# A change to a kernel

A Trainium2 kernel in Tile for eight cores. Each change is traced through the code before it is run; then its result is given, and at the end why.

## The inputs

From the reference program:

~~~python
D_MODEL = 1024
BATCH = 1
SEQ = 512
DEPTH = 1
NORM_EPS = 1e-6
D_FF = 2816
ATTN_HEAD_DIM = 64
ATTN_HEADS_PER_GROUP = 4
ATTN_GROUPS = ((128, 1), (512, 4), (2048, 16))
N_ATTN_GROUPS = 3
ATTN_WIDTH = N_ATTN_GROUPS * ATTN_HEADS_PER_GROUP * ATTN_HEAD_DIM
ATTN_OUT_WIDTH = ATTN_HEADS_PER_GROUP * ATTN_HEAD_DIM
ROPE_THETA = 500000.0
ROPE_DIM = ATTN_HEAD_DIM // 4
RWKV_HEAD_DIM = 64
RWKV_WIDTH = D_MODEL
RWKV_HEADS = RWKV_WIDTH // RWKV_HEAD_DIM
DECAY_LORA = 64
ICLR_LORA = 64
GATE_LORA = 160
RWKV_GN_EPS = 64e-5
RWKV_STREAM = 3 * RWKV_WIDTH + DECAY_LORA + ICLR_LORA + GATE_LORA
IN_COLS = 3 * ATTN_WIDTH + RWKV_STREAM + 2 * D_MODEL
kernel_name = 'hybrid_dilated_attn_rwkv7_macaron'
_drawn_inputs = setup_float32
def setup_float32(seed: int = 0) -> dict:
    key = jax.random.key(0)
    ks = iter(jax.random.split(key, 40))
    f32 = jnp.float32
    def nrm(shape, scale):
        return jax.random.normal(next(ks), shape, f32) * scale
    def gain(shape):
        return 1.0 + 0.05 * jax.random.normal(next(ks), shape, f32)
    L, D, F = DEPTH, D_MODEL, D_FF
    RW, H, N = RWKV_WIDTH, RWKV_HEADS, RWKV_HEAD_DIM
    return {
        'x': nrm((BATCH, SEQ, D), 1.0),
        'ffn1_norm': gain((L, D)),
        'ffn1_w_gate': nrm((L, D, F), D ** -0.5),
        'ffn1_w_up': nrm((L, D, F), D ** -0.5),
        'ffn1_w_down': nrm((L, F, D), F ** -0.5),
        'mix_norm': gain((L, D)),
        'w_in': nrm((L, D, IN_COLS), D ** -0.5),
        'gate_bias': nrm((L, 2 * D), 0.1),
        'attn_w_up': nrm((L, ATTN_OUT_WIDTH, D), ATTN_OUT_WIDTH ** -0.5),
        'rwkv_mu': jax.random.uniform(next(ks), (L, RWKV_STREAM), f32),
        'rwkv_w0': jax.random.uniform(next(ks), (L, RW), f32, -6.0, -1.0),
        'rwkv_w2': nrm((L, DECAY_LORA, RW), 0.1 * DECAY_LORA ** -0.5),
        'rwkv_a0': nrm((L, RW), 0.1),
        'rwkv_a2': nrm((L, ICLR_LORA, RW), 0.1 * ICLR_LORA ** -0.5),
        'rwkv_g2': nrm((L, GATE_LORA, RW), GATE_LORA ** -0.5),
        'rwkv_k_k': 0.85 + 0.05 * jax.random.normal(next(ks), (L, RW), f32),
        'rwkv_k_a': gain((L, RW)),
        'rwkv_r_k': nrm((L, H, N), 0.1),
        'rwkv_ln_w': gain((L, RW)),
        'rwkv_ln_b': nrm((L, RW), 0.02),
        'rwkv_w_out': nrm((L, RW, D), RW ** -0.5),
        'w_o': nrm((L, D, D), D ** -0.5),
        'ffn2_norm': gain((L, D)),
        'ffn2_w_gate': nrm((L, D, F), D ** -0.5),
        'ffn2_w_up': nrm((L, D, F), D ** -0.5),
        'ffn2_w_down': nrm((L, F, D), F ** -0.5),
        'final_norm': gain((D,)),
    }
def setup_float32(seed=0):
    import zlib
    import numpy as np
    out = dict(_drawn_inputs(seed))
    spreads = {}
    factors = {'gate_bias': 4.987,
     'rwkv_w2': 8.0,
     'rwkv_a0': 4.375,
     'rwkv_a2': 4.751,
     'rwkv_k_k': 4.424,
     'rwkv_k_a': 3.643,
     'rwkv_ln_w': 4.351,
     'rwkv_ln_b': 8.0,
     'ffn2_norm': 2.961}
    for name, (base, spread) in spreads.items():
        noise = np.random.default_rng([zlib.crc32(name.encode()), seed]).standard_normal(out[name].shape)
        drawn = base * np.exp(spread * noise) if base else spread * noise
        out[name] = jnp.asarray(drawn.astype(out[name].dtype))
    for name, factor in factors.items():
        out[name] = (out[name] * factor).astype(out[name].dtype)
    return out
def setup_inputs():
    return {k: jnp.asarray(v).astype(jnp.bfloat16) for k, v in setup_float32(0).items()}
~~~

## The kernel

This version passes the check below. Parts that the changes do not touch are left out, as marked.

~~~python
import numpy as np
import concourse.bass as bass
from concourse import mybir
FP = mybir.dt.float32
BF = mybir.dt.bfloat16
AF = mybir.ActivationFunctionType
OP = mybir.AluOpType
ALL = ("core_a", "core_b", "hbm")
GROUPS = [list(range(8))]
DBG_NAMES = []
DBG = False
S, D, F = 512, 1024, 2816
# ... lines 13 to 15 left out
EXPM05 = float(np.exp(-0.5))
# ... lines 17 to 33 left out
def _constants():
# ... lines 35 to 67 left out
    inv = 500000.0 ** (-np.arange(half) * (2.0 / 16))
    def rope(pos):
        ang = pos[None, :].astype(np.float64) * inv[:, None]
        c = np.ones((64, len(pos)))
        s = np.zeros((64, len(pos)))
        c[0:8] = c[8:16] = np.cos(ang)
        s[0:8] = s[8:16] = np.sin(ang)
        return np.concatenate([c, c], 0), np.concatenate([s, s], 0)
# ... lines 76 to 80 left out
    for h in range(2):
# ... lines 82 to 84 left out
        for r in (2 * h, 2 * h + 1):
# ... lines 86 to 91 left out
            ms.append(np.where(np.concatenate([m0, m1, m2], 1), 0.0, -1e30))
        percore.append(np.concatenate([c, s] + ms, 1))
    return _bf16(main), offs, _bf16(np.stack(percore))
def kernel(tc, ins, outs):
    nc = tc.nc
    V, A, T, G, SP = nc.vector, nc.scalar, nc.tensor, nc.gpsimd, nc.sync
# ... lines 98 to 103 left out
    LNEXP = "natural_log_exp_and_others"
    def dbg(name, ap):
        if DBG:
            t = nc.dram_tensor("dbg_" + name, list(ap.shape), ap.dtype)
            DBG_NAMES.append("dbg_" + name)
            SP.dma_start(out=t[tuple(slice(None) for _ in ap.shape)], in_=ap)
    ET = mybir.EngineType
    def after(inst, *others, sync=False):
        cls = mybir.DependencyClass.Sync if sync else mybir.DependencyClass.NoSync
        for o in others:
            tc.add_manual_dep(inst.ins, o.ins.name, mybir.DependencyInfo(cls, mybir.DependencyReason.SCHED_ONLY), reason="order")
        return inst
    from contextlib import ExitStack
    with ExitStack() as es:
        sb = es.enter_context(tc.sbuf_pool(name="sb", bufs=1))
        wk = es.enter_context(tc.sbuf_pool(name="wk", bufs=2))
        ps = es.enter_context(tc.psum_pool(name="ps", bufs=1))
        pcur = [sb]
        def st(shape, dt, name, tag=None, pool=None):
            return (pool or pcur[0]).tile(shape, dt, name=name, tag=tag or name)
        def scope(name):
            return tc.sbuf_pool(name=name, bufs=1, reuse_waits="tile")
        def pj(shape=(128, 512), dt=FP):
            return ps.tile(list(shape), dt, name="pj", tag="pj", bufs=3)
        def pkk(shape=(128, 512), dt=FP):
            return ps.tile(list(shape), dt, name="pkk", tag="pkk", bufs=1)
        def ph(H, shape=(128, 512), dt=FP):
            return ps.tile(list(shape), dt, name=f"ph{H}", tag=f"ph{H}", bufs=2)
        pid = SP.partition_id()
        pidg = G.partition_id()
# ... lines 134 to 139 stand in the diff
        xn = st([128, 4, 1024], BF, "xn", pool=p1p)
        idb = st([128, 256], BF, "idb")
        A.dma_start(out=idb[:], in_=cid_d[:, :])
        ident = idb[:, 0:128]
        blk = idb[:, 128:256]
        grow = st([8, 128], BF, "grow", pool=p1p)
        A.dma_start(out=grow[:], in_=ins["ffn1_norm"][0].rearrange("(a b) -> a b", a=8))
# ... lines 147 to 152 left out
        SP.dma_start(out=xo[:], in_=xf.rearrange("(n p) d -> p n d", p=128)[:, :, bass.ds(pid * 128, 128)])
        vrow = st([32, 128], BF, "vrow")
        vidx = {}
        G.memset(vrow[:], 0.0)
        def vload(names, ap, n=128):
            i = len(vidx)
            for q, nm in enumerate(names):
                vidx[nm] = i + q
            G.dma_start(out=vrow[i:i + len(names), 0:n], in_=ap)
        for nm in ("mix_norm", "rwkv_w0", "rwkv_a0", "rwkv_k_k", "rwkv_k_a", "rwkv_ln_w", "rwkv_ln_b", "ffn2_norm"):
# ... lines 163 to 165 left out
        vload(["mu_r", "mu_k", "mu_v"], mu3[:, bass.ds(pidg * 128, 128)])
        vload(["gbA", "gbR"], ins["gate_bias"][0].rearrange("(a b) -> a b", a=2)[:, bass.ds(pidg * 128, 128)])
        vload(["mu_l0", "mu_l1"], ins["rwkv_mu"][0, 3072:3328].rearrange("(a b) -> a b", a=2))
        vload(["mu_l2"], ins["rwkv_mu"][0:1, 3328:3360], 32)
        def load_down(name, src, pool, deps=None):
            w = st([128, 3, 8, 128], BF, name, pool=pool)
            v = src.rearrange("(r f) d -> f r d", r=8)
            for i, (o, n) in enumerate(PIECES):
# ... lines 174 to 183 left out
        w_lora = st([128, 8, 288], BF, "w_lora")
        SP.dma_start(out=w_lora[:], in_=win[:, :, C_L:C_L + 288])
        w_rkv = st([128, 3, 8, 128], BF, "w_rkv")
        SP.dma_start(out=w_rkv[:, 0], in_=win[:, :, bass.ds(pid * 128 + C_K, 128)])
        def mm(out, lhsT, rhs, start=True, stop=True):
            return T.matmul(out, lhsT=lhsT, rhs=rhs, start=start, stop=stop)
        eps = st([128, 4], FP, "eps")
        for i, e in enumerate((EPS, GN_EPS, 4 * EPS, 10.0 * float(np.log(2.0)))):
            V.memset(eps[:, i:i + 1], e)
        def rsqrt(out, in_, ei, scale=1.0):
# ... lines 194 to 196 left out
        def coll(bufs, sems):
            return tc.collective(replica_groups=GROUPS, shared_outs=bufs, sems=sems)
        def send(cc, sem, out, in_, pat=PAT):
            inc = cc.remote_dma_broadcast_einops(out, in_, remote_sem=sem, repeat=pat)
            cc.wait_inc(sem, inc, acquire=[out])
# ... lines 202 to 232 left out
        def ffn_hidden(cc, sems, halls, h, wgu, rsb, tag, first, mid=None):
            sit = iter(sems)
# ... lines 235 to 265 left out
        def send_ss(cc, sem, x, ssall, n=512):
            sq = wk.tile([128, 512], BF, name="sq", tag="sq")
# ... lines 268 to 274 left out
            send(cc, sem, ssall, sso[:, 0:n], "R p f -> S (R p) f")
            return last
        def token_rs(ssall, out, n=512):
            pb = ph(0)
            mm(pb[:, 0:n], ones16[:], ssall[:, 0:n])
            t = wk.tile([128, 512], FP, name="lnrs", tag="f32", bufs=2)
            a = A.activation(t[:, 0:n], pb[:, 0:n], AF.Ln, bias=eps[:, 0:1])
            return pb, (a, A.activation(out, t[:, 0:n], AF.Exp, scale=-0.5))
        xall = st([128, 8, 512], BF, "xall")
        ssall = st([8, 512], BF, "ssall")
# ... lines 285 to 288 left out
        vd = st([128, 8], FP, "vd")
        def vc(name, n=128):
            i = vidx[name]
            return vec[0:n, i:i + 1]
        with coll([h[:] for h in halls] + [xall[:], ssall[:]], 7) as cc:
            silu1 = ffn_hidden(cc, cc.sems, halls, h1, wgu1, rsb1, "a", True, mid=token_scales)
            for i, c0 in ((1, C_R), (2, C_V)):
                after(SP.dma_start(out=w_rkv[:, i], in_=win[:, :, bass.ds(pid * 128 + c0, 128)]), ffn_hidden.last, sync=True)
            xoT = st([128, 512], BF, "xoT", pool=p1p)
            tp = ph(1, [128, 4, 128], BF)
# ... lines 299 to 301 left out
            vps = ph(1, [128, 32], BF)
            T.transpose(vps[:], vrow[:], ident[0:32, 0:32])
            V.tensor_copy(vec[:], vps[:])
            for i, nm in enumerate(("rwkv_w0", "rwkv_a0", "rwkv_k_a")):
                V.tensor_scalar(vd[:, i:i + 1], vc(nm), 0.5, None, OP.mult)
            V.tensor_scalar(vd[:, 3:4], vc("rwkv_k_a"), -0.5, 1.0, OP.mult, OP.add)
            V.tensor_scalar(vd[:, 4:5], vc("gbA"), 0.5, None, OP.mult)
            V.tensor_scalar(vd[:, 5:6], vc("gbR"), 0.5, None, OP.mult)
            V.tensor_scalar(vd[:, 6:7], vc("mix_norm"), 0.5, None, OP.mult)
            V.tensor_scalar(vd[:, 7:8], vc("ffn2_norm"), 0.5, None, OP.mult)
            xog = st([128, 512], FP, "xog", pool=p1p)
            V.tensor_scalar(xog[:], xoT[:], vc("mix_norm"), None, OP.mult)
            om = st([128, 8], FP, "om", pool=sb)
            for i, nm in enumerate(("mu_r", "mu_v", "mu_l1", "mu_l2", "mu_l0", "mu_k")):
                V.tensor_scalar(om[:, i:i + 1], vc(nm), -1.0, 1.0, OP.mult, OP.add)
            pds = [ph(0, [128, 256]) for _ in range(2)]
# ... lines 318 to 323 left out
            tl1 = after(A.preload_act_table_set(LNEXP), silu1)
            for H in range(2):
                hs = slice(H * 256, (H + 1) * 256)
                f = [lambda: V.scalar_tensor_tensor(xg[:, hs], pds[H][:], vd[:, 6:7], xog[:, hs], OP.mult, OP.add),
                     lambda: V.scalar_tensor_tensor(x1[:, hs], pds[H][:], 0.5, xoT[:, hs], OP.mult, OP.add)]
                for g_ in f if H == 0 else f[::-1]:
                    g_()
                send(cc, cc.sems[4 + H], xall[:, :, hs], xg[:, hs])
            dbg("x1", x1[:])
            ssi = send_ss(cc, cc.sems[6], x1, ssall[:])
        def late(out, in_):
            after(SP.dma_start(out=out, in_=in_), ssi, sync=True)
# ... lines 336 to 342 stand in the diff
                late(w_at[:, :, sl, :], win[:, :, bass.ds(j_sp * 64 + part * 768 + g * 256, 64)])
        slots = list(enumerate(((1, 0), (2, 0), (0, 1), (0, 2), (1, 1), (1, 2), (2, 1), (2, 2), (0, 0))))
        load_at(slots[:2])
        late(cm[:], cmain_d[:, :])
        load_at(slots[2:])
        w_g = st([128, 2, 8, 128], BF, "w_g")
        for i in range(2):
            late(w_g[:, i], win[:, :, bass.ds(pid * 128 + C_G + i * 1024, 128)])
# ... lines 351 to 353 left out
        cpc = st([128, pc_np.shape[2]], BF, "cpc")
        late(cpc[:], cpc_d[bass.ds(half_sp, 1), :, :].rearrange("a p f -> (a p) f"))
# ... lines 356 to 362 left out
        late(gfin[:], ins["final_norm"][:].unsqueeze(0).broadcast_to([128, 128]))
        wgu2 = st([128, 8, 2 * FC], BF, "wgu2")
        late(wgu2[:, :, 0:FC], ins["ffn2_w_gate"][0].rearrange("(k p) f -> p k f", p=128))
        late(wgu2[:, :, FC:2 * FC], ins["ffn2_w_up"][0].rearrange("(k p) f -> p k f", p=128))
        wd2 = load_down("wd2", ins["ffn2_w_down"][0], sb, [ssi])
# ... lines 368 to 380 stand in the diff
        def proj(wfn, n=128, rhs=None, out=None, src=None):
            p = pj() if out is None else out
            for k in range(8):
                mm(p[0:n, :] if out is None else p, wfn(k), src[:, k, :] if rhs is None else rhs(k), k == 0, k == 7)
            return p
        def shift_post(ab, name):
            V.tensor_tensor(ab, ab, rsbh[:].unsqueeze(1).broadcast_to([128, 2, 512]), OP.mult)
            o = st([128, 512], BF, name)
            V.tensor_copy(o[:, 0:1], ab[:, 0, 0:1])
            V.tensor_tensor(o[:, 1:512], ab[:, 0, 1:512], ab[:, 1, 0:511], OP.add)
            return o
        def shift_norm(p, mu, omc, n, name):
            t1 = wk.tile([128, 512], BF, name="t1", tag="d", bufs=2)
            A.activation(t1[0:n, :], p[0:n, :], AF.Copy, scale=omc)
            o = st([128, 512], BF, name)
            V.tensor_copy(o[0:n, 0:1], t1[0:n, 0:1])
            V.scalar_tensor_tensor(o[0:n, 1:512], p[0:n, 0:511], mu, t1[0:n, 1:512], OP.mult, OP.add)
            return o
        c3 = lambda ap: ap.rearrange("p (m i) -> p m i", i=64)
        rmask = st([128, 8, 64], BF, "rmask")
        G.memset(rmask[:], 1.0)
        G.memset(rmask[:, :, 0:1], 0.0)
# ... lines 403 to 409 stand in the diff
        G.tensor_scalar(blkr[:], blk, vc("r_k"), None, OP.mult)
        tha = st([128, 512], BF, "tha")
        cs = st([128, 512], FP, "cs")
        kn = st([128, 512], BF, "kn")
        e2 = st([128, 512], BF, "e2")
        pc = st([128, 8], FP, "pc")
        at = st([128, 512], BF, "at")
        bt = st([128, 512], BF, "bt")
        kf = st([128, 512], BF, "kf")
        rt = st([128, 512], BF, "rt")
        kt = st([128, 512], BF, "kt")
        def raw(p, wfn, H):
            for k in range(8):
                r = mm(p[:, H * 256:(H + 1) * 256], wfn(k), xall[:, k, H * 256:(H + 1) * 256], k == 0, k == 7)
            return r
        def pre(i, part, p, H, col, eng):
            hs = slice(0, 512) if H is None else slice(H * 256, (H + 1) * 256)
            if eng is A:
                A.activation(abs_[i][:, part, hs], p[:, hs], AF.Copy, scale=col)
            else:
                V.tensor_scalar(abs_[i][:, part, hs], p[:, hs], col, None, OP.mult)
# ... lines 431 to 526 stand in the diff
            return ap.rearrange("p n h i -> p (n h) i")
        big, bigK, nat, ATs, cur, aoff, az, Wt = [{} for _ in range(8)]
        def tk(H, n, c):
            o = H * 256 + n * 128 + c * 64
# ... lines 531 to 533 left out
        def stage_A(H):
            B = st([128, 2, 2, 2, 64], BF, f"big{H}")
            ATc = st([128, 2, 2, 64], BF, f"ATc{H}")
            T0 = st([128, 2, 2, 2, 64], BF, f"T0{H}")
            ps_ = [ph(H, [128, 2, 2, 64]) for _ in range(2)]
            for h in range(2):
                for n in range(2):
                    for c in range(2):
                        t = tk(H, n, c)
                        mm(ps_[h][HS[c], n, 0, :], at[HS[h], t], bt[HS[h], t])
                        mm(ps_[h][HS[c], n, 1, :], bt[HS[h], t], at[HS[h], t])
            return lambda: mask_A(H, B, ATc, T0, ps_)
        def mask_A(H, B, ATc, T0, ps_):
# ... lines 547 to 550 left out
            V.tensor_tensor(f4(T0[:, 1]), f4(ATc[:]), b4("eye64"), OP.add)
            ATs[H] = ATc
            cur[H] = T0
        def stage_off(H, s):
            aoff[H, s] = st([128, 2, 2, 64], BF, f"aoff{H}{s}")
            G.tensor_tensor(f4(aoff[H, s][:]), big[H][:, :, :, 1, :].rearrange("p n h i -> p (n h) i"), b4(f"mk{s}"), OP.mult)
        def item_K(H, h):
# ... lines 558 to 560 left out
            for n in range(2):
                for c in range(2):
                    t = tk(H, n, c)
                    mm(p[HS[c], n, 0, :], kt[HS[h], t], at[HS[h], t])
                    mm(p[HS[c], n, 1, :], kt[HS[h], t], rt[HS[h], t])
                    mm(p[HS[c], n, 2, :], bt[HS[h], t], rt[HS[h], t])
            V.tensor_tensor(bigK[H][:, :, h].rearrange("p n a i -> p n (a i)"), p[:].rearrange("p n a i -> p n (a i)"), b4c("mkr", 0, 192), OP.mult)
        def item_N(H):
            N_ = st([128, 4, 2, 128], BF, f"nat{H}")
            p = pkk([128, 4, 2, 128], BF)
            for q, src in enumerate((bt, kt, vz, at)):
# ... lines 572 to 625 left out
        def stage_M(H):
            W, N_ = Wt[H], nat[H]
            for c in range(2):
# ... lines 629 to 634 left out
                V.tensor_tensor(par(MT, H, c), p[:, 0], b4("eye64", 2), OP.add)
                pcv = pc[:].rearrange("p (H n c) -> p H n c", H=2, c=2)[:, H, :, c]
                V.tensor_tensor(par(Np, H, c), p[:, 1], pcv.unsqueeze(2).broadcast_to([128, 2, 64]), OP.mult)
        def stage_G(H, c):
            W, N_ = Wt[H], nat[H]
            p = pkk([128, 2, 2, 64])
            for n in range(2):
                for h in range(2):
                    mm(p[HS[h], 0, n, :], W[HS[c], 0, n, h, :], bigK[H][HS[c], n, h, 2, :])
                    mm(p[HS[h], 1, n, :], W[HS[c], 1, n, h, :], bigK[H][HS[c], n, h, 2, :], True, False)
                    mm(p[HS[h], 1, n, :], N_[HS[c], 2, n, HS[h]], bigK[H][HS[c], n, h, 1, :], False, True)
            V.tensor_tensor(par(GT, H, c), p[:, 0], rt[:].rearrange("p (H n c i) -> p H n c i", H=2, c=2, i=64)[:, H, :, c, :], OP.add)
            A.copy(par(Y12, H, c), p[:, 1])
        def state(m):
            if m == 0:
                V.tensor_copy(Sst[:, 1, :], Np[:, 0, :])
                return
            p = ph(m // 4, [128, 64])
            for h in range(2):
                mm(p[HS[h], :], MT[HS[h], m, :], Sst[HS[h], m, :])
            V.scalar_tensor_tensor(Sst[:, m + 1, :], p[:], pc[:, m:m + 1], Np[:, m, :], OP.mult, OP.add)
        orw = st([128, 512], BF, "orw")
        fillers = []
        def stage_Y(H):
            hs = HB[H]
            Yb = st([128, 4, 64], BF, f"Yb{H}")
            p = ph(H, [128, 4, 64])
            for q in range(4):
                m = H * 4 + q
                if m:
                    for h in range(2):
                        mm(p[HS[h], q, :], Sst[HS[h], m, :], GT[HS[h], m, :])
            q0 = 1 if H == 0 else 0
            V.tensor_tensor(Yb[:, q0:4], p[:, q0:4], Y12[:, H * 4 + q0:H * 4 + 4], OP.add)
            if H == 0:
                V.tensor_copy(Yb[:, 0], Y12[:, 0])
            yield
            pce = ph(H, [128, 256])
            mm(pce[:], K("cen"), Yb[:].rearrange("p m i -> p (m i)"))
            ysq = wk.tile([128, 256], BF, name="ysq", tag="ysq")
            A.activation(ysq[:], pce[:], AF.Square)
            yield
            pvv = ph(H, [128, 256])
            mm(pvv[:], K("blkm"), ysq[:])
            rst = wk.tile([128, 256], FP, name="rst", tag="rst")
# ... lines 680 to 694 stand in the diff
        qk = st([128, 2, 256], BF, "qk")
        v12 = st([128, 256], BF, "v12")
        q0 = st([64, 256], BF, "q0")
        qkr = st([128, 512], BF, "qkr")
        q0r = st([64, 256], BF, "q0r")
# ... lines 700 to 734 stand in the diff
            p = pj()
            mm(p[0:n, 0:N], K("perm")[0:n, 0:n], x)
            t = wk.tile([128, 512], BF, name="rp", tag="rp")
            V.tensor_tensor(v(t[0:n, 0:N]), v(p[0:n, 0:N]), sin, OP.mult)
# ... lines 739 to 771 stand in the diff
            nm = [wk.tile([128, 8], FP, name="nm", tag="nm") for _ in range(2)]
            for rr in range(2):
                qs = slice(rr * 128, (rr + 1) * 128)
                s1r = s1[:, rr * 256:(rr + 1) * 256]
                mm(s1r, ident, amask(rr)[:, 512:768], True, False)
                for g in range(2):
                    mm(s1r[:, g * 128:(g + 1) * 128], qz[:, g, qs], qkr[:, 256 + rr * 128:256 + (rr + 1) * 128], False, g == 1)
                mm(s0[rr][:], ident, amask(rr)[:, 0:512], True, False)
                mm(s0[rr][:], q0r[:, qs], k0r[:], False, True)
                V.reduce_max(nm[rr][:, 1:2], s1r, axis=mybir.AxisListType.X)
                yield
                V.reduce_max(nm[rr][:, 0:1], s0[rr][:], axis=mybir.AxisListType.X)
                yield
            prs = []
            for rr in range(2):
                n_ = nm[rr]
                pr = wk.tile([128, 768], BF, name="pr", tag="pr")
                prs.append(pr)
                V.tensor_tensor(n_[:, 2:3], n_[:, 0:1], n_[:, 1:2], OP.max)
                V.tensor_scalar(n_[:, 2:3], n_[:, 2:3], -0.125, None, OP.mult)
                for q, (s_, o, w) in enumerate(((s0[rr][:], 0, 512), (s1[:, rr * 256:(rr + 1) * 256], 512, 256))):
                    A.activation(pr[:, o:o + w], s_, AF.Exp, scale=0.125, bias=n_[:, 2:3], accum_out=n_[:, 3 + q:4 + q])
                yield
            pps, prTs = [], []
            for rr in range(2):
                n_ = nm[rr]
                V.tensor_tensor(n_[:, 5:6], n_[:, 3:4], n_[:, 4:5], OP.add)
                V.reciprocal(n_[:, 6:7], n_[:, 5:6])
                V.tensor_scalar(prs[rr][:], prs[rr][:], n_[:, 6:7], None, OP.mult)
                yield
                pp = pj([128, 6, 128], BF)
                for t in range(6):
                    T.transpose(pp[:, t, :], prs[rr][:, t * 128:(t + 1) * 128], ident)
                prT = wk.tile([128, 6, 128], BF, name="prT", tag="prT")
                A.copy(prT[:], pp[:])
                prTs.append(prT)
            yield
            for rr in range(2):
                qs = slice(rr * 128, (rr + 1) * 128)
                pat = pj([64, 128])
                for t in range(6):
                    lv = v0n[:, t, :] if t < 4 else v12n[:, rr, (t - 4) * 64:(t - 3) * 64]
                    mm(pat[:], lv, prTs[rr][:, t, :], t == 0, t == 5)
                V.tensor_copy(ato[:, qs], pat[:])
                yield
            while "cc" not in done:
# ... lines 818 to 838 stand in the diff
            mm(pg2[:], g2[0:32, 1, :], zls[1][0:32, :], False, True)
            A.copy(gg[:], pg2[:])
            yield
# ... lines 842 to 847 stand in the diff
        def fill(us, q=True):
            if q:
                next(sz_, None)
                next(sq_, None)
            credit[0] += us
            while credit[0] > 0:
                c = next(sp_, None)
                if c is None:
# ... lines 856 to 877 stand in the diff
        none = lambda: None
        jobs = iter([job_rk, lambda: item_K(0, 0), lambda: item_K(0, 1), lambda: item_K(1, 0), lambda: item_K(1, 1),
                     none, lambda: item_N(0), lambda: item_N(1), lambda: item_Z(0), lambda: item_Z(1)])
        for q, sr in enumerate(SS):
# ... lines 882 to 949 stand in the diff
        for hh in range(2):
            for jj in range(4):
                mm(pya[:, hh * 256:(hh + 1) * 256], w_up[:, jj, :], atall[:, 2 * jj + hh, :], jj == 0, jj == 3)
        mA = st([128, 512], BF, "mA")
        V.scalar_tensor_tensor(
            mA[:].rearrange("p (l q) -> p q l", q=4), gates[0][:].rearrange("p (l q) -> p q l", q=4), 1.0,
            pya[:].rearrange("p (q l) -> p q l", q=4), OP.add, OP.mult)
        mg = st([128, 512], BF, "mg")
        for H in range(2):
            hs = slice(H * 256, (H + 1) * 256)
            pyr = ph(H, [128, 256])
            for k in range(8):
                mm(pyr[:], w_out[:, k, :], oall[:, k, hs], k == 0, k == 7)
            mR = wk.tile([128, 256], BF, name="mR", tag="mR")
            V.scalar_tensor_tensor(mR[:], gates[1][:, hs], 1.0, pyr[:], OP.add, OP.mult)
            V.tensor_tensor(mg[:, hs], mA[:, hs], mR[:], OP.add)
            send(cc, sems[3 + H], mall[:, :, hs], mg[:, hs])
        A.preload_act_table_set(LNEXP)
        pxs = []
        for H in range(2):
            px = ph(H, [128, 256])
            for k in range(8):
                mm(px[:], w_o[:, k, :], mall[:, k, HB[H]], k == 0, k == 7)
            pxs.append(px)
        for H in range(2):
            hs = HB[H]
            V.scalar_tensor_tensor(x2g[:, hs], pxs[H][:], vd[:, 7:8], x1h[:, hs], OP.mult, OP.add)
            send(cc, sems[5 + H], x2all[:, :, hs], x2g[:, hs])
            V.scalar_tensor_tensor(x2[:, hs], pxs[H][:], 0.5, x1[:, hs], OP.mult, OP.add)
            send_ss(cc, sems[7 + H], x2[:, hs], ss2all[H][:], 256)
        dbg("x2", x2[:])
        A.copy(x2b[:], x2[:])
        cc2.__exit__(None, None, None)
        pmx.__exit__(None, None, None)
        p2 = scope("p2")
        pcur[0] = p2p = p2.__enter__()
        halls = [st([128, 8, 512], BF, f"hallb{i}") for i in range(3)]
        fall = st([128, 8, 4, 129], BF, "fall")
        cc3 = coll([h[:] for h in halls] + [fall[:]], 7)
        cc = cc3.__enter__()
        sems = list(cc.sems)
        rs_i = iter(range(2))
        def token_scales2():
            H = next(rs_i)
            token_rs(ss2all[H], rsb2[:, H * 256:(H + 1) * 256], 256)
            if H == 1:
                A.preload_act_table_set("silu_and_others")
        if True:
            hid2 = ffn_hidden(cc, sems, halls, x2all, wgu2, rsb2, "b", False, mid=token_scales2)
# ... lines 999 to 1010 left out
        for t in range(4):
# ... lines 1012 to 1017 left out
            if t % 2:
                send(cc, sems[5 + t // 2], fall[:, :, t - 1:t + 1, :], fin[:, t - 1:t + 1, :], "R p t f -> S p R t f")
# ... lines 1020 to 1031 left out
~~~

## The check

Each version is built for the chip and then run in the instruction-level simulator with its race detector on. The run must end, and the outputs must be finite and agree with the reference within bounds. A version can fail by a data race, a semaphore race, a deadlock, NaN or inf, wrong values, a read of memory that it has not written, or a refusal by the build. The simulator fills memory that was never written with NaN and refuses most reads of bytes that still belong to an earlier tile. Tile gives a tile its slot at its first write; tiles of one tag take their slots in the order in which the code first writes them, while other ready work may be reordered; a deadlock over slots is found when the kernel is built. The race detector takes semaphore waits and drains, with what follows from them, as order. Queue order serves between TensorE's matmuls and transposes, except in the row-tile case below; on another engine it does not order a compute instruction's write after an earlier compute instruction's read, whatever the distance. It also counts as data races, when nothing orders them, two engines on one PSUM bank and 32-partition quadrant, reads included; two matmuls from different row tiles of one tiling mode into one bank and quadrant; and two Pool instructions in which different Q7 cores both read or both write the same 16 partitions, the cores being counted from each operand's start partition. A wait on an engine's compute instruction covers its earlier compute instructions. Most reads of SBUF or PSUM bytes last written under another tensor's name are refused, padding included.

## Change 1, to the kernel above

~~~diff
--- before.py
+++ after.py
@@ -134,6 +134,7 @@
         half_sp = SP.snap(pid % 2)
         j_sp = SP.snap(pid // 2)
         half_t = T.snap(T.partition_id() % 2)
+        half_g = G.snap(pidg % 2)
         p1 = scope("p1")
         p1p = p1.__enter__()
         xf = ins["x"].rearrange("b s d -> (b s) d")
@@ -336,7 +337,6 @@
         w2 = st([128, 128], BF, "w2")
         late(w2[0:64, :], ins["rwkv_w2"][0])
         late(w2[64:128, :], ins["rwkv_a2"][0])
-        w_g = st([128, 2, 8, 128], BF, "w_g")
         w_at = st([128, 8, 9, 64], BF, "w_at")
         def load_at(sls):
             for sl, (part, g) in sls:
@@ -368,13 +368,13 @@
         x2 = st([128, 512], FP, "x2")
         x2b = st([128, 512], BF, "x2b")
         x2g = st([128, 512], BF, "x2g")
-        x2all = st([128, 8, 512], BF, "x2all")
+        x2all = xall
+        mall = st([128, 8, 512], BF, "mall")
         ss2all = [st([8, 256], BF, f"ss2all{q}") for q in range(2)]
         rsb2 = st([128, 512], FP, "rsb2")
         p1.__exit__(None, None, None)
         pmx = scope("pmx")
         pcur[0] = pmx.__enter__()
-        mall = xall
         atall = st([64, 8, 256], BF, "atall")
         oall = st([128, 8, 512], BF, "oall")
         rsbh = st([128, 512], BF, "rsbh")
@@ -403,7 +403,6 @@
         e1 = st([128, 8, 65], BF, "e1")
         G.memset(e1[:, :, 0:1], 1.0)
         abs_ = [oall[:, 2 * i:2 * i + 2, :] for i in range(4)]
-        xh = x2all
         qz = st([128, 2, 256], BF, "qz")
         G.memset(qz[:], 0.0)
         blkr = st([128, 128], BF, "blkr")
@@ -431,96 +430,106 @@
         WL, WK, WR, WV = (lambda k: w_lora[:, k, 0:128]), (lambda k: w_rkv[:, 0, k, :]), (lambda k: w_rkv[:, 1, k, :]), (lambda k: w_rkv[:, 2, k, :])
         ml, mk_, mr, mv = vc("mu_l0"), vc("mu_k"), vc("mu_r"), vc("mu_v")
         ol, ok_, or_, ov = om[:, 4:5], om[:, 5:6], om[:, 0:1], om[:, 1:2]
-        def xnorm(e, k):
-            e.tensor_tensor(xh[:, k, :], xall[:, k, :], rsbh[:], OP.mult)
         mae = tc.manual_schedule(engines={ET.Activation, ET.DVE, ET.Pool})
         mae.__enter__()
         HB = (slice(0, 256), slice(256, 512))
-        p_l, p_k = pj(), pj()
-        raw(p_l, WL, 0)
-        pre(0, 0, p_l, 0, ol, A)
-        pre(0, 1, p_l, 0, ml, A)
-        raw(p_k, WK, 0)
-        pre(1, 0, p_k, 0, ok_, A)
-        pre(1, 1, p_k, 0, mk_, V)
-        pb, _ = token_rs(ssall, rsbh[:])
-        raw(p_l, WL, 1)
-        pre(0, 0, p_l, 1, ol, V)
-        pre(0, 1, p_l, 1, ml, V)
-        A.preload_act_table_set("exp_and_others")
-        zl0 = shift_post(abs_[0], "zl0")
-        for k in (2, 3, 4, 5, 6, 7):
-            xnorm(G, k)
-        raw(p_k, WK, 1)
-        pre(1, 0, p_k, 1, ok_, A)
-        pre(1, 1, p_k, 1, mk_, V)
-        A.activation(zl0[0:64, :], zl0[0:64, :], AF.Tanh)
-        p_r = pj()
-        raw(p_r, WR, 0)
-        raw(p_r, WR, 1)
-        pre(2, 0, p_r, None, or_, A)
-        kz = shift_post(abs_[1], "kz")
-        pu_ = ph(0)
-        mm(pu_[:], w2[0:64, :], zl0[0:64, :])
-        thw = wk.tile([128, 512], FP, name="thw", tag="f32", bufs=2)
-        A.activation(thw[:], pu_[:], AF.Tanh, scale=0.5, bias=vd[:, 0:1])
-        pa_ = ph(1)
-        mm(pa_[:], w2[64:128, :], zl0[64:128, :])
-        A.activation(tha[:], pa_[:], AF.Tanh, scale=0.5, bias=vd[:, 1:2])
-        A.preload_act_table_set(LNEXP)
-        pre(2, 1, p_r, None, mr, A)
         rz = st([128, 512], BF, "rz")
         vz = st([128, 512], BF, "vz")
+        cosp, sinp = cpc[:, 0:256], cpc[:, 256:512]
+        rsq = st([128, 256], BF, "rsq")
+        cosr = st([128, 256], BF, "cosr")
+        sinr = st([128, 256], BF, "sinr")
+        def zs(p, z, H):
+            hs = HB[H]
+            V.tensor_tensor(z[:, hs], p[:, hs], rsbh[:, hs], OP.mult)
+        def mix(z, o, omc, mu, H):
+            a = wk.tile([128, 256], BF, name="mxa", tag="mxa")
+            hs = HB[H]
+            V.tensor_scalar(a[:], z[:, hs], omc, None, OP.mult)
+            if H == 0:
+                V.tensor_copy(o[:, 0:1], a[:, 0:1])
+                V.scalar_tensor_tensor(o[:, 1:256], z[:, 0:255], mu, a[:, 1:256], OP.mult, OP.add)
+            else:
+                V.scalar_tensor_tensor(o[:, hs], z[:, 255:511], mu, a[:], OP.mult, OP.add)
         def r_mult(i, H, e):
             ab = abs_[i][:, :, HB[H]]
             e.tensor_tensor(ab, ab, rsbh[:, HB[H]].unsqueeze(1).broadcast_to([128, 2, 256]), OP.mult)
         def r_add(i, o, e):
             e.tensor_copy(o[:, 0:1], abs_[i][:, 0, 0:1])
             e.tensor_tensor(o[:, 1:512], abs_[i][:, 0, 1:512], abs_[i][:, 1, 0:511], OP.add)
+        zl0 = st([128, 512], BF, "zl0")
+        kz = st([128, 512], BF, "kz")
+        zr = [wk.tile([128, 512], BF, name="zr", tag="zr") for _ in range(2)]
+        p_l, p_k, p_r = pj(), pj(), pj()
+        raw(p_l, WL, 0)
+        raw(p_k, WK, 0)
+        token_rs(ssall, rsbh[:])
+        A.preload_act_table_set("exp_and_others")
+        raw(p_l, WL, 1)
+        zs(p_l, zr[0], 0)
+        mix(zr[0], zl0, ol, ml, 0)
+        raw(p_k, WK, 1)
+        zs(p_l, zr[0], 1)
+        mix(zr[0], zl0, ol, ml, 1)
+        A.activation(zl0[0:64, :], zl0[0:64, :], AF.Tanh)
+        raw(p_r, WR, 0)
+        pu_ = ph(0)
+        mm(pu_[:], w2[0:64, :], zl0[0:64, :])
+        pa_ = ph(1)
+        mm(pa_[:], w2[64:128, :], zl0[64:128, :])
+        thw = wk.tile([128, 512], FP, name="thw", tag="f32", bufs=2)
+        A.activation(thw[:], pu_[:], AF.Tanh, scale=0.5, bias=vd[:, 0:1])
+        A.activation(tha[:], pa_[:], AF.Tanh, scale=0.5, bias=vd[:, 1:2])
+        A.preload_act_table_set(LNEXP)
+        rsv = rsbh[:].rearrange("p (l r) -> p l r", r=4)[:, :, bass.ds(half_g * 2, 2)].rearrange("p l r -> p r l")
+        G.tensor_copy(rsq[:].rearrange("p (r l) -> p r l", r=2), rsv)
+        G.tensor_tensor(cosr[:], cosp, rsq[:], OP.mult)
+        G.tensor_tensor(sinr[:], sinp, rsq[:], OP.mult)
         for H in range(2):
-            r_mult(2, H, G)
-        r_add(2, rz, G)
+            zs(p_k, zr[1], H)
+            mix(zr[1], kz, ok_, mk_, H)
+        raw(p_r, WR, 1)
         kk = wk.tile([128, 512], BF, name="kk", tag="kk", bufs=1)
+        ksq = wk.tile([128, 512], BF, name="ksq", tag="sq")
         V.tensor_scalar(kk[:], kz[:], vc("rwkv_k_k"), None, OP.mult)
-        ksq = wk.tile([128, 512], BF, name="ksq", tag="sq")
         V.tensor_tensor(ksq[:], kk[:], kk[:], OP.mult)
+        lw = wk.tile([128, 512], FP, name="lw", tag="f32", bufs=2)
+        V.tensor_scalar(lw[:], thw[:], 1.0, -0.5 * EXPM05, OP.add, OP.mult)
+        rm = rmask[:].rearrange("p a b -> p (a b)")
+        def scan(H):
+            V.tensor_tensor_scan(cs[:, HB[H]], rm[:, HB[H]], lw[:, HB[H]], 0.0, OP.mult, OP.add)
         p_v = pj()
         raw(p_v, WV, 0)
         pk = ph(0)
         mm(pk[:], blk, ksq[:])
         raw(p_v, WV, 1)
-        lw = wk.tile([128, 512], FP, name="lw", tag="f32", bufs=2)
-        V.tensor_scalar(lw[:], thw[:], 1.0, -0.5 * EXPM05, OP.add, OP.mult)
-        rm = rmask[:].rearrange("p a b -> p (a b)")
-        def scan(H):
-            V.tensor_tensor_scan(cs[:, HB[H]], rm[:, HB[H]], lw[:, HB[H]], 0.0, OP.mult, OP.add)
+        pre(2, 0, p_r, None, or_, A)
+        pre(2, 1, p_r, None, mr, A)
+        for H in range(2):
+            r_mult(2, H, G)
+        r_add(2, rz, G)
+        inv = wk.tile([128, 512], FP, name="inv", tag="inv", bufs=1)
+        invh = wk.tile([128, 512], BF, name="invh", tag="d", bufs=2)
+        nak = wk.tile([128, 512], BF, name="nak", tag="d", bufs=2)
         scan(0)
-        inv = wk.tile([128, 512], FP, name="inv", tag="inv", bufs=1)
         V.tensor_scalar(inv[:], pk[:], 1e-24, None, OP.max)
+        for H in range(2):
+            A.activation(inv[:, HB[H]], inv[:, HB[H]], AF.Ln, scale=float(2.0 ** 20))
+            A.activation(invh[:, HB[H]], inv[:, HB[H]], AF.Exp, scale=-0.5, bias=eps[:, 3:4])
+            A.activation(e1[:, 4 * H:4 * H + 4, 1:65], c3(cs[:, HB[H]]), AF.Exp)
+            A.activation(e2[:, HB[H]], cs[:, HB[H]], AF.Exp, scale=-1.0)
         scan(1)
-        A.activation(inv[:], inv[:], AF.Ln, scale=float(2.0 ** 20))
-        invh = wk.tile([128, 512], BF, name="invh", tag="d", bufs=2)
-        A.activation(invh[:], inv[:], AF.Exp, scale=-0.5, bias=eps[:, 3:4])
-        nak = wk.tile([128, 512], BF, name="nak", tag="d", bufs=2)
+        A.activation(pc[:], c3(cs[:])[:, :, 63], AF.Exp)
         V.tensor_scalar(nak[:], tha[:], -0.5, -0.5, OP.mult, OP.add)
         V.tensor_scalar(kf[:], tha[:], vd[:, 2:3], vd[:, 3:4], OP.mult, OP.add)
-        V.tensor_tensor(kf[:], kf[:], kz[:], OP.mult)
-        xnorm(V, 0)
-        V.tensor_tensor(kn[:], kk[:], invh[:], OP.mult)
-        xnorm(V, 1)
-        V.tensor_tensor(nak[:], nak[:], kn[:], OP.mult)
         for H in range(2):
-            A.activation(e1[:, 4 * H:4 * H + 4, 1:65], c3(cs[:, HB[H]]), AF.Exp)
-            A.activation(e2[:, HB[H]], cs[:, HB[H]], AF.Exp, scale=-1.0)
-        A.activation(pc[:], c3(cs[:])[:, :, 63], AF.Exp)
+            hs = HB[H]
+            V.tensor_tensor(kn[:, hs], kk[:, hs], invh[:, hs], OP.mult)
+            V.tensor_tensor(nak[:, hs], nak[:, hs], kn[:, hs], OP.mult)
+            V.tensor_tensor(c3(at[:, hs]), c3(kn[:, hs]), e1[:, 4 * H:4 * H + 4, 0:64], OP.mult)
+            V.tensor_tensor(bt[:, hs], nak[:, hs], e2[:, hs], OP.mult)
         pre(3, 0, p_v, None, ov, A)
         pre(3, 1, p_v, None, mv, A)
-        A.preload_act_table_set("exp_and_others")
-        def decayed(H):
-            V.tensor_tensor(c3(at[:, HB[H]]), c3(kn[:, HB[H]]), e1[:, 4 * H:4 * H + 4, 0:64], OP.mult)
-            V.tensor_tensor(bt[:, HB[H]], nak[:, HB[H]], e2[:, HB[H]], OP.mult)
-        decayed(0)
-        decayed(1)
         def b4(name, n=4, w=64):
             return K(name).unsqueeze(1).broadcast_to([128, n, w])
         def f4(ap):
@@ -680,15 +689,15 @@
             rsqrt(rst[:], pvv[:], 1)
             yield
             yn = wk.tile([128, 256], BF, name="yn", tag="yn")
-            V.tensor_tensor(yn[:], pce[:], rst[:], OP.mult)
-            V.scalar_tensor_tensor(yn[:], yn[:], vc("rwkv_ln_w"), bon[:, hs], OP.mult, OP.add)
-            V.scalar_tensor_tensor(orw[:, hs], yn[:], vc("rwkv_ln_b"), gg[:, hs], OP.add, OP.mult)
+            V.scalar_tensor_tensor(yn[:], pce[:], vc("rwkv_ln_w"), rst[:], OP.mult, OP.mult)
+            V.tensor_tensor(yn[:], yn[:], bon[:, hs], OP.add)
+            V.tensor_tensor(orw[:, hs], yn[:], gg[:, hs], OP.mult)
             send(cc, sems[H], oall[:, :, hs], orw[:, hs])
         bon = st([128, 512], BF, "bon")
         gg = st([128, 512], BF, "gg")
         ato = st([64, 256], BF, "ato")
         def projg(out, wfn, rhs):
-            for q, k in enumerate((2, 3, 4, 5, 6, 7, 0, 1)):
+            for q, k in enumerate(range(8)):
                 mm(out, wfn(k), rhs(k), q == 0, q == 7)
                 yield out.shape[-1] * 0.00052
         kv0 = st([128, 512], BF, "kv0")
@@ -700,35 +709,42 @@
         k0r = st([64, 512], BF, "k0r")
         v0n = st([128, 4, 64], BF, "v0n")
         v12n = st([128, 2, 128], BF, "v12n")
-        cosp, sinp = cpc[:, 0:256], cpc[:, 256:512]
         amask = lambda rr: cpc[:, 512 + rr * 768:512 + (rr + 1) * 768]
-        xv = xh[:].rearrange("p k (l r) -> p k l r", r=4)
+        xv = xall[:].rearrange("p k (l r) -> p k l r", r=4)
         done = set()
         zls = {}
         def stream_p():
-            xhr = lambda k: xh[:, k, :]
+            xhr = lambda k: xall[:, k, :]
             xqr = lambda k: xv[:, k, :, bass.ds(half_t * 2, 2)].rearrange("p l r -> p r l")
             wsl = lambda a, b: (lambda k: w_at[:, k, a:b, :].rearrange("p a b -> p (a b)"))
+            for i, (n, nm_, c0) in enumerate(((128, "mu_l1", 128), (32, "mu_l2", 256))):
+                pz = pj()
+                yield from projg(pz[0:n, :], lambda k: w_lora[:, k, c0:c0 + n], xhr)
+                zn = wk.tile([128, 512], BF, name="zn", tag="zr")
+                V.tensor_tensor(zn[0:n, :], pz[0:n, :], rsbh[0:n, :], OP.mult)
+                t1 = wk.tile([128, 512], BF, name="t1", tag="d", bufs=2)
+                A.activation(t1[0:n, :], zn[0:n, :], AF.Copy, scale=om[0:n, 2 + i:3 + i])
+                yield 0.0
+                o = st([128, 512], BF, f"zl{i + 1}")
+                V.tensor_copy(o[0:n, 0:1], t1[0:n, 0:1])
+                V.scalar_tensor_tensor(o[0:n, 1:512], zn[0:n, 0:511], vc(nm_, n), t1[0:n, 1:512], OP.mult, OP.add)
+                zls[i] = o
+            done.add("zl")
             pkv = pj()
             yield from projg(pkv[:], wsl(0, 2), xhr)
-            A.copy(kv0[:], pkv[:])
+            V.tensor_tensor(kv0[:], pkv[:], rsbh[:], OP.mult)
+            done.add("kv0")
             pqk = pj()
             yield from projg(pqk[:, 0:256], wsl(2, 4), xqr)
             yield from projg(pqk[:, 256:512], wsl(4, 6), xqr)
             A.copy(qk[:].rearrange("p a b -> p (a b)"), pqk[:])
+            done.add("qk")
             pqv = pj()
             yield from projg(pqv[:, 0:256], wsl(6, 8), xqr)
             yield from projg(pqv[0:64, 256:512], wsl(8, 9), xqr)
-            A.copy(v12[:], pqv[:, 0:256])
-            A.copy(q0[:], pqv[0:64, 256:512])
+            V.tensor_tensor(v12[:], pqv[:, 0:256], rsq[:], OP.mult)
+            V.tensor_copy(q0[:], pqv[0:64, 256:512])
             done.add("qkv")
-            for i, (n, nm_, c0) in enumerate(((128, "mu_l1", 128), (32, "mu_l2", 256))):
-                pz = pj()
-                if i:
-                    done.add("zl2")
-                yield from projg(pz[0:n, :], lambda k: w_lora[:, k, c0:c0 + n], xhr)
-                zls[i] = shift_norm(pz, vc(nm_, n), om[0:n, 2 + i:3 + i], n, f"zl{i + 1}")
-            done.add("zl")
         def rope(x, xo_, n, N, cos, sin, two):
             v = (lambda ap: ap.rearrange("p (a b) -> p a b", a=2)) if two else (lambda ap: ap)
             G.tensor_tensor(v(xo_), v(x), cos, OP.mult)
@@ -739,33 +755,40 @@
             yield
             V.tensor_tensor(xo_, xo_, t[0:n, 0:N], OP.add)
         def stream_q():
-            while "qkv" not in done:
-                yield
-            yield
             two = lambda ap: ap.unsqueeze(1).broadcast_to([128, 2, 256])
-            r1 = rope(qk[:].rearrange("p a b -> p (a b)"), qkr[:], 128, 512, two(cosp), two(sinp), True)
-            r2 = rope(q0[:], q0r[:], 64, 256, cosp[0:64], sinp[0:64], False)
+            r1 = rope(qk[:].rearrange("p a b -> p (a b)"), qkr[:], 128, 512, two(cosr[:]), two(sinr[:]), True)
+            r2 = rope(q0[:], q0r[:], 64, 256, cosr[0:64], sinr[0:64], False)
             r3 = rope(kv0[0:64, :], k0r[:], 64, 512, K("cosn")[0:64], K("sinn")[0:64], False)
-            next(r1)
-            yield
-            next(r2)
+            while "kv0" not in done:
+                yield
+            yield
+            next(r3)
+            yield
             pv = pj([128, 4, 64], BF)
             for t in range(4):
                 T.transpose(pv[:, t, :], kv0[64:128, t * 128:(t + 1) * 128], ident[64:128, 64:128])
             A.copy(v0n[:], pv[:])
+            next(r3, None)
+            while "qk" not in done:
+                yield
+            yield
+            next(r1)
+            yield
             next(r1, None)
             for g in range(2):
                 G.tensor_copy(qz[HS[g], g, :], qkr[HS[g], 0:256])
-            yield
-            next(r3)
+            while "qkv" not in done:
+                yield
+            yield
+            next(r2)
+            yield
             pv = pj([128, 2, 128], BF)
             for t in range(2):
                 T.transpose(pv[:, t, :], v12[:, t * 128:(t + 1) * 128], ident)
             A.copy(v12n[:], pv[:])
             next(r2, None)
             yield
-            next(r3, None)
-            while "zl2" not in done:
+            while "gn" not in done:
                 yield
             s1 = pj()
             s0 = [pj(), pkk()]
@@ -818,21 +841,24 @@
                 yield
             send(cc, sems[2], atall[:], ato[:])
             done.add("att")
-        A_tables = []
         def stream_z():
             while "zl" not in done:
                 yield
             yield
+            ez = [wk.tile([128, 512], FP, name="ez", tag="f32", bufs=2) for _ in range(2)]
             for i, n in enumerate((128, 32)):
                 z = zls[i]
-                A.activation(z[0:n, :], z[0:n, :], AF.Tanh, scale=0.5)
-            A_tables.append(1)
+                A.activation(ez[i][0:n, :], z[0:n, :], AF.Exp, scale=-1.0)
+            while "rz" not in done:
+                yield
             rk = wk.tile([128, 512], BF, name="rk", tag="rk", bufs=1)
             G.tensor_tensor(rk[:], rz[:], kf[:], OP.mult)
             yield
             for i, n in enumerate((128, 32)):
                 z = zls[i]
-                V.tensor_scalar(z[0:n, :], z[0:n, :], 0.5, 0.5, OP.mult, OP.add)
+                V.tensor_scalar(ez[i][0:n, :], ez[i][0:n, :], 1.0, None, OP.add)
+                with nc.allow_low_precision(reason="sigmoid in bf16, no sums"):
+                    V.reciprocal(z[0:n, :], ez[i][0:n, :])
             yield
             pg2 = pj()
             mm(pg2[:], g2[:, 0, :], zls[0][:], True, False)
@@ -842,6 +868,7 @@
             pbn = pj()
             mm(pbn[:], blkr[:], rk[:])
             V.tensor_tensor(bon[:], pbn[:], vz[:], OP.mult)
+            V.tensor_scalar(bon[:], bon[:], vc("rwkv_ln_b"), None, OP.add)
             done.add("z")
         sp_, sq_, sz_ = stream_p(), stream_q(), stream_z()
         credit = [0.0]
@@ -856,22 +883,24 @@
                     credit[0] = 0.0
                     break
                 credit[0] -= c
-        fill(1.6)
-        mA0, mA1 = stage_A(0), stage_A(1)
+        mA0 = stage_A(0)
+        fill(0.3)
+        mA1 = stage_A(1)
         mA0()
         stage_off(0, 4)
+        V.tensor_tensor(kf[:], kf[:], kz[:], OP.mult)
         SS = (1, 4, 8, 16, 32)
-        fill(0.6)
+        fill(0.3)
         X0 = round_X(0, 1)
         mA1()
+        stage_off(1, 4)
         r_mult(3, 0, G)
-        stage_off(1, 4)
         r_mult(3, 1, G)
         stage_off(0, 8)
         r_add(3, vz, G)
         for H, s_ in ((1, 8), (0, 16), (1, 16), (0, 32), (1, 32)):
             stage_off(H, s_)
-        fill(0.5)
+        done.add("rz")
         def job_rk():
             V.tensor_tensor(c3(rt[:]), c3(rz[:]), e1[:, :, 1:65], OP.mult)
             V.tensor_tensor(kt[:], kf[:], e2[:], OP.mult)
@@ -882,68 +911,71 @@
             round_T(0, sr, X0)
             X1 = round_X(1, sr)
             next(jobs)()
-            fill(0.5)
+            fill(0.45)
             if q < 4:
                 X0 = round_X(0, SS[q + 1])
             else:
                 stage_W(0)
             round_T(1, sr, X1)
             next(jobs)()
-            fill(0.5)
+            fill(0.45)
+        cc2 = coll([oall[:], mall[:], atall[:], x2all[:], ss2all[0][:], ss2all[1][:]], 9)
+        cc = cc2.__enter__()
+        sems = list(cc.sems)
+        done.add("cc")
         stage_M(0)
         state(0)
-        fill(0.2)
+        fill(0.3)
         state(1)
         stage_W(1)
         fill(0.3)
         state(2)
         stage_M(1)
-        fill(0.2)
+        fill(0.3)
+        stage_G(0, 0)
         state(3)
-        stage_G(0, 0)
-        fill(0.2)
+        fill(0.3)
+        stage_G(0, 1)
         state(4)
-        stage_G(0, 1)
-        fill(0.2)
-        state(5)
-        stage_G(1, 0)
-        fill(0.3)
-        state(6)
-        stage_G(1, 1)
         y0 = stage_Y(0)
         next(y0)
         fill(0.3)
-        y1 = stage_Y(1)
-        next(y1)
+        stage_G(1, 0)
+        state(5)
         next(y0)
         fill(0.3)
+        stage_G(1, 1)
+        state(6)
+        next(y0)
+        fill(0.2)
+        y1 = stage_Y(1)
         next(y1)
         while "z" not in done:
             fill(0.4)
-        cc2 = coll([oall[:], mall[:], atall[:], x2all[:], ss2all[0][:], ss2all[1][:]], 9)
-        cc = cc2.__enter__()
-        sems = list(cc.sems)
-        done.add("cc")
-        A.preload_act_table_set(LNEXP)
-        next(y0)
+        next(y0, None)
+        fill(0.2)
         next(y1)
-        next(y0, None)
+        fill(0.2)
+        next(y1)
         next(y1, None)
+        done.add("gn")
+        while "qkv" not in done:
+            fill(0.5)
         gates = []
         for i in range(2):
             pgt = ph(i)
             for k in range(8):
-                mm(pgt[:], w_g[:, i, k, :], xh[:, k, :], k == 0, k == 7)
+                mm(pgt[:], w_g[:, i, k, :], xall[:, k, :], k == 0, k == 7)
                 if k % 4 == 3:
                     next(sq_, None)
-            gates.append(pgt)
+            gt = st([128, 512], BF, f"gate{i}")
+            V.tensor_tensor(gt[:], pgt[:], rsbh[:], OP.mult)
+            gates.append(gt)
         while "att" not in done:
-            next(sq_, None)
+            fill(0.5)
         A.preload_act_table_set("exp_and_others")
         for i in range(2):
-            gt = st([128, 512], BF, f"gate{i}")
-            A.activation(gt[:], gates[i][:], AF.Tanh, scale=0.5, bias=vd[:, 4 + i:5 + i])
-            gates[i] = gt
+            A.activation(gates[i][:], gates[i][:], AF.Tanh, scale=0.5, bias=vd[:, 4 + i:5 + i])
         x1h = st([128, 512], FP, "x1h")
         V.tensor_scalar(x1h[:], x1[:], vc("ffn2_norm"), None, OP.mult)
         pya = pj()
~~~

### Trace

1. The hunks in order.
 - `half_g` is a new Pool register.
 - `w_g`'s early allocation goes; a left-in line later already allocates `w_g`.
 - `x2all = xall`, and `mall` becomes its own `sb` tile.
 - `xh` goes.
 - The opening is rewritten with `zs`, `mix`, `zr`, `rsq`, `cosr`, `sinr`, and in-place halves of `inv`.
 - The stage_Y tail is reordered, with `rwkv_ln_b` folded into `bon`.
 - stream_p, stream_q and stream_z are reordered with new `done` keys.
 - `cc2` opens earlier.
 - The gates are scaled by `rsbh`.

2. Algebra of the raw projections. Before, `xh = xall*rsbh` fed the projections. Now the raw `xall` is projected and the result scaled per token: `kv0` by `rsbh`, `v12` by `rsq`, the gates by `rsbh`, `zn` by `rsbh`. `qk` and `q0` stay raw and take their scale through `cosr`, `sinr`. Rope permutes rows only, and the scale depends on the column alone, so folding it into cos and sin is exact. `qkr[:, 256:512]`, the k half, is covered by `two`. For k0r, `kv0` is already scaled and uses the plain `cosn`. This closes.

3. `rsq` index. `rsv` views `rsbh` as (l r), r=4, takes r in half_g*2..+2 and reorders to p r l: 2 x 128. `xqr` uses `half_t*2` with "p l r -> p r l", the same order. `half_g` comes from `pidg % 2`, as `half_t` comes from T's partition id. Pool reads SBUF only: `rsbh`, `cpc`. The rotated second factor also sits at the permuted row but the same column, so `sinr` serves. It agrees.

4. `mix` by hand. H=0: a = z[0:256]*omc; o[0]=a[0]; o[1:256]=z[0:255]*mu + a[1:256]. H=1: o[256:512]=z[255:511]*mu + a, 256 wide, and z[255] was written by `zs` with H=0. `zr[0]` is written half by half; `mxa` has two slots and is released by readers on DVE. Rows 64:128 of zl0 stay linear while 0:64 get Tanh, as before. For p_k, `zs(p_k, ...)` follows both raws. In the original, the shift after multiplication by rsbh was of the product with token t-1's scale, and z[t-1] carries it too. Same values.

5. Is `p_l, p_k, p_r = pj(),pj(),pj()` safe with three slots, then `p_v = pj()`? p_v takes p_l's slot, whose last reader is `zs(p_l, zr[0], 1)`, issued before. The first writes run in the order p_l, p_k, p_r, p_v. `raw(p_l, WL, 1)` writes the same bank as `zs(p_l,..,0)` reads, but `zs` comes after it in code, so the dependency is ordered. For p_k, raw H=1 precedes all its readers. `raw(p_r, WR, 1)` precedes `pre(2,...)`. The start flag for columns 256:512 clears the bank's bits, yet half 0 was complete by then. This closes.

6. Tag `zr`, bufs 2 from `wk`: `zr[0]`, `zr[1]`, then two `zn` in stream_p, [128,512] bf16. zn 0 takes zr[0]'s slot, last read by mix H=1; zn 1 takes zr[1]'s, last read in the kz mix. First-write order agrees. Tag `d`, bufs 2: `invh`, `nak`, then `t1` twice. invh is written by ACT first, and `nak` by DVE after. t1 0 needs invh released, whose last reader is `kn` for H=1, before the fills. t1 1 needs nak's last read, `bt` H=1. Both precede. In the old code `nak` also followed `invh` here.

7. Tag `f32`, bufs 2, fp32: lnrs, thw, lw, then ez[0], ez[1]. `token_rs` writes lnrs (slot A), thw slot B, lw takes A. ez[0] takes B after lw's read of thw and the read of thw ends: closed. ez[1] takes A after the scans. ez is a `wk.tile` call at the stream's second resume, first write at `A.activation(ez[i]...)`. The stage_Y rsqrt may use tag f32 or not; that line is left out. If it did, the ez readers `V.reciprocal` precede the next stage in the stream, and `while "z" not in done` runs before the second y1 step. But `next(y0)` runs several times earlier, in the state section; ez releases depend on resumes of stream_z, and fill calls many `next(sz_)` before. Does the schedule order matter? With mae engines in manual order on ACT and DVE, an ACT write waiting for a DVE reader later behind it could cycle. Count the resumes in step 9.

8. The second hazard: `inv` halves. `inv[:, HB[H]]` in place by Ln then Exp into invh; inv is fully written by the DVE max. e1 and e2 for H=1 read cs[:,256:512] on ACT while `scan(1)` is issued AFTER this loop in program text. The loop for H=1 has `A.activation(e1[:, 4:8, 1:65], c3(cs[:, 256:512]), AF.Exp)` and `e2[:, 256:512]`, and the only writer of `cs[:, 256:512]` is `scan(1)`, whose line `scan(1)` stands below the loop's end. In the diff, the context lines run: `scan(0)`, then `inv` max, then `+ for H in range(2):` with the four added activations, then the context ` scan(1)`, then `+ A.activation(pc[:]...)`. In the old code scan(1) came before any e1. So is `cs` written elsewhere? `cs = st([128, 512], FP, "cs")` has no memset. `scan` writes `cs[:, HB[H]]` alone. Tile tracks dependencies in code order: a read traced before the write gets no RAW edge; the later scan(1) gets a WAR edge on it.

9. So at H=1 ACT reads columns 256:512 of `cs`. Those bytes are unwritten under the name `cs`: the tile in `pmx` reuses space or is fresh, holding NaN or another tile's bytes, and the check refuses either. Could partial tracking matter, as the slot was allocated at scan(0)'s write? Tile gives the slot at that first write, covering 512 columns, but the second half was not written. Failing read is therefore certain, on every schedule, since scan(1) must follow the read. Whether it shows as a refused read or as NaN: memory never written is NaN in the simulator, and bytes last written under another tensor's name are refused. The pool `pmx` opens where `p1` closed, with halls, wgu1 and others; cs's bytes likely lie in the released p1 area, which is a refused read. For a truly fresh area it is also an uninitialised read.

10. The remaining places, briefly. Stage_Z: with `rz` marked before the SS loop, `rk` reads `kf` after the `kf*kz` multiply. `bon` adding ln_b before `gg` gives (pce*ln_w*rst + v*r + ln_b)*gg, the same as before. The `x2all = xall` reuse: remote writes into `xall` by sends follow the collective `cc2` opening with x2all among its buffers; the gates read xall after the opening, but the send of x2 by any peer needs that peer's mall from all cores, hence after local gate reads. `mall` is now its own sb tile, so its 8 KiB replaces x2all's.

11. Weighing. The scaling algebra, slot reuse and PSUM banks hold in the printed lines. The fault met first is the read of `cs[:, 256:512]` by the e1 and e2 activations before `scan(1)`; no line writes those columns earlier, so it holds on every schedule. The version is expected to fail by reading memory not yet written or still another tile's; NaN is the second possibility.

Verdict before the run: it reads memory that it has not written, or goes out of bounds (chance of passing: 4 in 100).

### Result

The version read memory that it had not written, or went out of bounds.

~~~text
concourse.bass_interp.WorkerFailure: Worker process crashed during simulation: 1 (exit code 1), 2 (exit code 1), 3 (exit code 1), 4 (exit code 1), 5 (exit code 1), 6 (exit code 1), 7 (exit code 1), 8 (exit code 1)
Worker 1 raised RuntimeError: Attempt to read data for sbuf tensor cs_526 (id: 79) accessed memory that's potentially conflicting with
- wgu1_121 (line 123, id: 9)
- xo_124 (line 123, id: 10)
~~~

## Trying a fix

Steps 8 and 9 found it: Worker 1's refused read of `cs_526` (id 79) is the H=1 `e1` activation, ahead of `scan(1)`, over bytes of `wgu1_121` and `xo_124`. A repair can trace `scan(1)` before the loop, leaving the half-wise activations as they are.

~~~diff
--- before.py
+++ after.py
@@ -514,4 +514,5 @@
         scan(0)
         V.tensor_scalar(inv[:], pk[:], 1e-24, None, OP.max)
+        scan(1)
         for H in range(2):
             A.activation(inv[:, HB[H]], inv[:, HB[H]], AF.Ln, scale=float(2.0 ** 20))
@@ -519,5 +520,4 @@
             A.activation(e1[:, 4 * H:4 * H + 4, 1:65], c3(cs[:, HB[H]]), AF.Exp)
             A.activation(e2[:, HB[H]], cs[:, HB[H]], AF.Exp, scale=-1.0)
-        scan(1)
         A.activation(pc[:], c3(cs[:])[:, :, 63], AF.Exp)
         V.tensor_scalar(nak[:], tha[:], -0.5, -0.5, OP.mult, OP.add)
~~~

Both halves of `cs` are now written before the loop, so the reads for `e1`, `e2` and `pc` follow a real write. `scan(1)` needs only `rmask` and `lw`, both earlier, so no wait cycle arises, and no tile or slot is added. The failing run got past the build, so space and slots held. What remains is a race or a wrong value that the early stop hid, mainly around `xall` doubling as `x2all`; the chain through `mall` appears to cover it. Chance of passing: 82 in 100.

The patched version passed the check.

The run confirms that the moved `scan(1)` is enough for the check; the patched version was not run on a chip. It cures the fault, and by the printed lines it gives up no part of the change: the H = 0 activations need only `scan(0)` and the `inv` max, which both stand ahead of `scan(1)`. Directly after `scan(0)` would also do. The try calls the refused read "the H=1 `e1` activation"; the message names no instruction, so `e1` is only likely, by ScalarE's order.

## Why change 1 failed

The deciding rule is that Tile takes dependencies in code order: a read traced before its writer gets no edge from it, and the writer waits for the read instead. The check's own rule then refuses bytes last written under another tensor's name. Before the change `scan(1)` stood above both activations.

A chip would be harmed too: by the code, `e1`, `e2` and then `at` and `bt` for half 1 would be computed from stale bytes.

The trace in hindsight. The verdict before the run was right. Step 8 decided it, and step 9 named the refused read of released bytes. The message settles step 9's doubt between a fresh area and a reused one.

Step 7 is unfinished: it says "Count the resumes in step 9", and step 9 counts none. The `f32` order of `ez` against the stage_Y tail therefore stayed open, partly on left-out lines; the patched version passed with that order unchanged.

Step 10's "peer's mall from all cores, hence after local gate reads" rests on the printed order: gate matmuls, then `gates`, then `mA` and `mR`, then the `mall` send. That supports it, and the patched version has the same reuse of `xall`.

One clause of step 7 is false: `ez` is not made at the stream's second resume. `while "zl" not in done:` holds `stream_z` until `stream_p` has finished both `zl` projections, and the two opening `fill(0.3)` calls do not get that far; `ez` comes at the second resume after `zl` is done. The verdict does not rest on it.

To carry over. When reads in a loop over halves move up in the code, as those of `cs` did here, check for each trip that the writer of that half stands above it, because Tile orders a read only after writes traced before it.
